# A change to a kernel

A Trainium2 kernel in Tile. Each change is traced through the code before it is run; then its result is given, and at the end why.

## The inputs

From the reference program:

~~~python
D_MODEL = 2048
BATCH = 1
SEQ = 256
DEPTH = 2
N_MIXERS = 2
N_MLSTM = (DEPTH + 1) // 2
N_FOX = DEPTH // 2
MLSTM_HEADS = 4
MLSTM_DQK = D_MODEL // (2 * MLSTM_HEADS)
MLSTM_DV = D_MODEL // MLSTM_HEADS
MLSTM_QK = MLSTM_HEADS * MLSTM_DQK
MLSTM_V = MLSTM_HEADS * MLSTM_DV
MLSTM_IN = 2 * MLSTM_QK + 2 * MLSTM_V + 2 * MLSTM_HEADS
MLSTM_CHUNK = 64
GATE_SOFTCAP = 15.0
FOX_HEAD_DIM = 128
FOX_HEADS = D_MODEL // FOX_HEAD_DIM
FOX_IN = 3 * D_MODEL + FOX_HEADS
Q_BLOCK = 128
FFN_MULT = 256
D_FF = ((8 * D_MODEL + 3 * FFN_MULT - 1) // (3 * FFN_MULT)) * FFN_MULT
EPS = 1e-6
kernel_name = "hybrid_mlstm_fox_adaln_trunk"
_drawn_inputs = setup_inputs
def setup_inputs(seed: int = 0) -> dict:
    key = jax.random.key(seed)
    ks = jax.random.split(key, 20)
    f32 = jnp.float32
    nrm = lambda k, shape, s: jax.random.normal(k, shape, f32) * s
    x = nrm(ks[0], (BATCH, SEQ, D_MODEL), 1.0)
    c = nrm(ks[1], (BATCH, D_MODEL), 1.0)
    ada_w = nrm(ks[2], (DEPTH, D_MODEL, 6 * D_MODEL), 0.5 * D_MODEL ** -0.5)
    ada_b = nrm(ks[3], (DEPTH, 6 * D_MODEL), 0.02)
    norm_mix_w = 1.0 + nrm(ks[4], (DEPTH, D_MODEL), 0.05)
    norm_ffn_w = 1.0 + nrm(ks[5], (DEPTH, D_MODEL), 0.05)
    mlstm_w_in = nrm(ks[6], (N_MLSTM, D_MODEL, MLSTM_IN), D_MODEL ** -0.5)
    b_i = nrm(ks[7], (N_MLSTM, MLSTM_HEADS), 0.1)
    b_f = jnp.linspace(3.0, 6.0, MLSTM_HEADS, dtype=f32)[None, :] + nrm(ks[8], (N_MLSTM, MLSTM_HEADS), 0.1)
    mlstm_b_gates = jnp.concatenate([b_i, b_f], axis=-1)
    mlstm_norm_w = 1.0 + nrm(ks[9], (N_MLSTM, MLSTM_V), 0.05)
    mlstm_w_out = nrm(ks[10], (N_MLSTM, MLSTM_V, D_MODEL), MLSTM_V ** -0.5)
    fox_w_in = nrm(ks[11], (N_FOX, D_MODEL, FOX_IN), D_MODEL ** -0.5)
    fox_b_f = 4.0 + nrm(ks[12], (N_FOX, FOX_HEADS), 0.5)
    fox_w_out = nrm(ks[13], (N_FOX, D_MODEL, D_MODEL), D_MODEL ** -0.5)
    ffn_w_gate_up = nrm(ks[14], (DEPTH, D_MODEL, 2 * D_FF), D_MODEL ** -0.5)
    ffn_w_down = nrm(ks[15], (DEPTH, D_FF, D_MODEL), D_FF ** -0.5)
    final_norm_w = 1.0 + nrm(ks[16], (D_MODEL,), 0.05)
    return {"x": x, "c": c, "ada_w": ada_w, "ada_b": ada_b,
            "norm_mix_w": norm_mix_w, "norm_ffn_w": norm_ffn_w,
            "mlstm_w_in": mlstm_w_in, "mlstm_b_gates": mlstm_b_gates,
            "mlstm_norm_w": mlstm_norm_w, "mlstm_w_out": mlstm_w_out,
            "fox_w_in": fox_w_in, "fox_b_f": fox_b_f, "fox_w_out": fox_w_out,
            "ffn_w_gate_up": ffn_w_gate_up, "ffn_w_down": ffn_w_down,
            "final_norm_w": final_norm_w}
def setup_inputs(seed=0):
    import zlib
    import numpy as np
    out = dict(_drawn_inputs(seed))
    spreads = {}
    factors = {'norm_mix_w': 3.048, 'mlstm_norm_w': 6.476, 'fox_b_f': 82.288}
    for name, (base, spread) in spreads.items():
        noise = np.random.default_rng([zlib.crc32(name.encode()), seed]).standard_normal(out[name].shape)
        drawn = base * np.exp(spread * noise) if base else spread * noise
        out[name] = __import__('jax').numpy.asarray(drawn.astype(out[name].dtype))
    for name, factor in factors.items():
        out[name] = (out[name] * factor).astype(out[name].dtype)
    return out
~~~

## The kernel

This version passes the check below. Parts that the changes do not touch are left out, as marked.

~~~python
from contextlib import ExitStack
from itertools import chain
import concourse.bass as bass
import concourse.tile as tile
from concourse import mybir
from concourse._compat import with_exitstack
from concourse.masks import make_identity
F32 = mybir.dt.float32
F32R = mybir.dt.float32r
BF16 = mybir.dt.bfloat16
AF = mybir.ActivationFunctionType
ALU = mybir.AluOpType
AX = mybir.AxisListType
ET = mybir.EngineType
P = 128
T = 256
D = 2048
KT = D // P
DFF = 5632
EPS = 1e-6
X_CUTS = ((0, 4), (4, 8), (8, 12), (12, 15), (15, 16))
NEG = -1e30
QN = (6, 9)
CFG = dict(first=4, pace=(1.0, 1.0, 1.0), n2=4, lr=(0.9, 0.9, 0.95, 1.0, 1.15), sr=0.95, nsplit=11,
    r0=(0.75, 0.7, 0.8, 0.5), fr=0.66, r1=(0.3, 0.3, 0.3, 0.3))
@with_exitstack
def kernel_body(
    ctx: ExitStack,
    tc: tile.TileContext,
    x, c, ada_w, params, w_in, w_gates, b_gates, w_out,
    fox_in, fox_gates, fox_b, fox_out, gate_up, down, final_norm_w, out,
):
    nc = tc.nc
    const = ctx.enter_context(tc.tile_pool(name="const", bufs=1))
    slots = ctx.enter_context(tc.tile_pool(name="slots", bufs=16))
    rawp = ctx.enter_context(tc.tile_pool(name="rawp", bufs=5))
    splitp = ctx.enter_context(tc.tile_pool(name="splitp", bufs=4))
    tmp = ctx.enter_context(tc.tile_pool(name="tmp", bufs=4))
    att = ctx.enter_context(tc.tile_pool(name="att", bufs=1))
    psum = ctx.enter_context(tc.tile_pool(name="psum", bufs=6, space=bass.MemoryType.PSUM))
    aux = ctx.enter_context(tc.tile_pool(name="aux", bufs=2, space=bass.MemoryType.PSUM))
    dram = ctx.enter_context(tc.tile_pool(name="dram", bufs=4, space=bass.MemoryType.DRAM))
    n_name = [0]
    def nm(s):
        n_name[0] += 1
        return f"{s}_{n_name[0]}"
    def slot(dt=F32):
        return slots.tile([P, 1024], dt, tag="slot", name=nm("slot"))
    def bank():
        return psum.tile([P, 512], F32, tag="mm", name=nm("mm"))
    def abank():
        return aux.tile([P, 512], F32, tag="aux", name=nm("aux"))
    def t512():
        return tmp.tile([P, 512], F32, tag="t512", name=nm("t512"))
    def t256():
        return t512()[:, :T]
    def small(shape, tag, dt=F32, bufs=2):
        return att.tile(shape, dt, tag=tag, name=nm(tag), bufs=bufs)
    ident = const.tile([P, P], F32, name="ident")
    make_identity(nc, ident)
    identb = const.tile([P, P], BF16, name="identb")
    make_identity(nc, identb)
    ones = const.tile([P, P], F32, name="ones")
    nc.gpsimd.memset(ones, 1.0)
    eps_t = const.tile([P, 1], F32, name="eps_t")
    nc.gpsimd.memset(eps_t, EPS)
    sel = const.tile([96, 16], BF16, name="sel")
    nc.gpsimd.memset(sel, 0.0)
# ... lines 69 to 73 left out
    mask = const.tile([P, P], BF16, name="mask")
    nc.gpsimd.memset(mask, 0.0)
    nc.gpsimd.affine_select(
        out=mask, in_=mask, pattern=[[-1, P]], compare_op=ALU.is_ge,
        fill=NEG, base=0, channel_multiplier=1,
    )
    crow = slot()[:1, :]
    crow2 = slot()[:1, :]
    nc.scalar.dma_start(crow, c[:, :1024])
    nc.scalar.dma_start(crow2, c[:, 1024:])
    prm = const.tile([P, 272], F32, name="prm")
    bg_m = const.tile([64, 1], F32, name="bg_m")
    nc.vector.memset(bg_m, 0.0)
    nc.gpsimd.dma_start(bg_m[0:4, :], b_gates[0, 0:4][:, None])
    nc.gpsimd.dma_start(bg_m[32:36, :], b_gates[0, 4:8][:, None])
    bg_f = const.tile([16, 1], F32, name="bg_f")
    nc.gpsimd.dma_start(bg_f, fox_b[0][:, None])
    mods = [const.tile([P, 96], F32, name=f"mods{i}") for i in range(2)]
    acc = [const.tile([P, 96], F32, name=f"acc{i}") for i in range(2)]
    g_raw = const.tile([P, KT, 8], F32, name="g_raw")
    junk0 = const.tile([P, 1], F32, name="junk0")
    R = const.tile([P, T], F32, name="R")
    X = const.tile([P, 2, D], F32, name="X")
    xs = [slot().rearrange("p (k t) -> p k t", t=T) for _ in range(4)]
    xT = [xs[k // 4][:, k % 4, :] for k in range(KT)]
    hT = const.tile([P, KT, 2 * T], F32R, name="hT")
    start_order = ctx.enter_context(ExitStack())
    start_order.enter_context(tc.manual_schedule(engines={ET.PE, ET.DVE, ET.Activation, ET.SP}))
    for i, (k0, k1) in enumerate(X_CUTS):
        nc.sync.dma_start(xs[k0 // 4][:, k0 % 4 : (k1 - 1) % 4 + 1, :], x[:, k0:k1, :])
        if i == 1:
            nc.sync.dma_start(prm, params)
    nc.gpsimd.dma_start(g_raw, w_gates)
    cs = const.tile([P, D], F32, name="cs")
    nc.vector.memset(junk0, 0.0)
    nc.scalar.activation(junk0, junk0, AF.Silu)
    cps = []
    for i, row in enumerate((crow, crow2)):
        for j in range(2):
            ps = bank()
            nc.tensor.matmul(
                ps, ones[:1, :P], row[:, 512 * j : 512 * (j + 1)], start=True, stop=True
            )
            cps.append(ps)
    def squares(i, eng):
        k0, k1 = X_CUTS[i]
        src = xs[k0 // 4][:, k0 % 4 : (k1 - 1) % 4 + 1, :].rearrange("p k t -> p (k t)")
        s = slot()[:, : (k1 - k0) * T]
        if eng is nc.scalar:
            nc.scalar.square(s, src)
        else:
            nc.vector.tensor_tensor(s, src, src, op=ALU.mult)
        return s
    def cond(i):
        nc.scalar.activation(cs[:, 512 * i : 512 * (i + 1)], cps[i], AF.Silu)
    sq = squares(0, nc.vector)
    s1 = squares(1, nc.scalar)
    cond(0)
    nc.vector.tensor_tensor(sq, sq, s1, op=ALU.add)
    s2 = squares(2, nc.scalar)
    cond(1)
    nc.vector.tensor_tensor(sq, sq, s2, op=ALU.add)
    s3 = squares(3, nc.scalar)
    s_end = squares(4, nc.scalar)
    cond(2)
    nc.vector.tensor_tensor(sq[:, : 3 * T], sq[:, : 3 * T], s3, op=ALU.add)
    cond(3)
    nw_mix = [prm[:, 0:16], prm[:, 16:32]]
    nw_ffn = [prm[:, 32:48], prm[:, 48:64]]
    nw_hs = prm[:, 64:80]
    adb = [prm[:, 80:176], prm[:, 176:272]]
    SH1, SC1, G1, SH2, SC2, G2 = range(6)
    for layer in range(2):
        for vec, nw in ((SC1, nw_mix), (SC2, nw_ffn)):
            b = adb[layer][:, 16 * vec : 16 * vec + 16]
            nc.vector.scalar_tensor_tensor(
                out=b, in0=b, scalar=1.0, in1=nw[layer], op0=ALU.add, op1=ALU.mult
            )
    def set_mods(layer, vec, k0, n):
        j = slice(16 * vec + k0, 16 * vec + k0 + n)
        m, a, b = mods[layer][:, j], acc[layer][:, j], adb[layer][:, j]
        if vec in (SC1, SC2):
            nw = (nw_mix if vec == SC1 else nw_ffn)[layer][:, k0 : k0 + n]
            if n == 1:
                nc.vector.scalar_tensor_tensor(
                    out=m, in0=a, scalar=nw, in1=b, op0=ALU.mult, op1=ALU.add
                )
                return
            nc.vector.tensor_tensor(m, a, nw, op=ALU.mult)
            a = m
        nc.vector.tensor_tensor(m, a, b, op=ALU.add)
    def ada_tile(layer, vec, k):
        j = 16 * vec + k
        raw = rawp.tile([P, D], F32, tag="raw", name=nm("ada"))
        nc.sync.dma_start(raw, ada_w[layer, j])
        nc.vector.scalar_tensor_tensor(
            out=raw, in0=raw, scalar=1.0, in1=cs, op0=ALU.mult, op1=ALU.mult,
            accum_out=acc[layer][:, j : j + 1],
        )
    background = []
    credit = [0.0]
    done = set()
    def want(layer, *vecs, halves=(0, 1)):
        for q in (q for h in halves for q in (2 * h, 2 * h + 1)):
            for v in vecs:
                background.extend((layer, v, k) for k in range(4 * q, 4 * q + 4))
    pending = []
    def grow_all():
        while pending:
            grow(*pending.pop(0))
    def bg(n):
        credit[0] += n
        while credit[0] >= 1.0 and background:
            credit[0] -= 1.0
            layer, v, k = background.pop(0)
            ada_tile(layer, v, k)
            if k % 4 == 3:
                set_mods(layer, v, k - 3, 4)
                done.add((layer, v, k // 4))
                if v in (G1, G2) and all((layer, v, q) in done for q in range(4)):
                    pending.append((layer, v))
        credit[0] = min(credit[0], 1.0)
    def need(layer, v, q):
        while (layer, v, q) not in done:
            assert background
            bg(1.0)
    steps = []
    later = []
    def settle(n=0):
        while len(later) > n:
            later.pop(0)()
    def drain(n=None):
        if steps:
            settle()
        for _ in range(len(steps) if n is None else min(n, len(steps))):
            steps.pop(0)()
    def tick(n, adv=1):
        drain(adv)
        grow_all()
        bg(n)
    def fetch(w, k0, nk, c0):
        raw = rawp.tile([P, nk, 512], F32, tag="raw", name=nm("raw"))
        nc.sync.dma_start(raw, w[c0 // 512, k0 // 4, :, k0 % 4 : k0 % 4 + nk, :])
        return raw
    def split(raw, j, aside=False):
        if aside:
            hi, lo = (slot(F32R).rearrange("p (k c) -> p k c", c=512) for _ in range(2))
        else:
            hi = splitp.tile([P, 2, 512], F32R, tag="hi", name=nm("hi"))
            lo = splitp.tile([P, 2, 512], F32R, tag="lo", name=nm("lo"))
        nc.scalar.copy(hi, raw[:, j : j + 2, :])
        nc.vector.tensor_tensor(lo, raw[:, j : j + 2, :], hi.bitcast(F32), op=ALU.subtract)
        return [(hi[:, i, :], lo[:, i, :]) for i in range(2)]
    def load_w(w, k0, nk, c0):
        raw = fetch(w, k0, nk, c0)
        return [p for j in range(0, nk, 2) for p in split(raw, j)]
    def mm_b(ps, hi, lo, rhs, first, last):
        def big():
            nc.tensor.matmul(ps, hi, rhs, start=first, stop=last, skip_group_check=True)
        def little():
            nc.tensor.matmul(
                ps[:, T:], lo, rhs[:, :T], start=False, stop=False, skip_group_check=True
            )
        if last:
# ... lines 238 to 242 left out
    def mm_t(ps, hi, lo, act, t, first, last):
        a = act[:, t * P : (t + 1) * P]
        b = act[:, T + t * P : T + (t + 1) * P]
        nc.tensor.matmul(ps, a, hi, start=first, stop=False, skip_group_check=True)
        nc.tensor.matmul(ps, a, lo, start=False, stop=False, skip_group_check=True)
        nc.tensor.matmul(ps, b, hi, start=False, stop=last, skip_group_check=True)
    def mm_a(ps, hi, lo, act, first, last):
        for t in range(2):
            mm_t(ps[t], hi, lo, act, t, first, last)
    def group_b(w, nk, c0, act, evac, bgn, adv=1):
        banks = [bank() for _ in range(4)]
        for k in range(0, nk, 4):
            ws = load_w(w, k, 4, c0)
            for m in range(4):
                cols = slice(m * P, (m + 1) * P)
                for j, (hi, lo) in enumerate(ws):
                    mm_b(
                        banks[m], hi[:, cols], lo[:, cols], act(k + j), k + j == 0, k + j == nk - 1
# ... lines 261 to 265 left out
    def flush():
        while late:
            late.pop(0)()
    def group_a(
        w, c0, act, bgn, adv=1, ka=0, kb=KT, row0=0, seed=None, banks=None, before=None, each=None
    ):
        begun = banks is not None or seed is not None
        if banks is None:
            banks = [bank() for _ in range(2)]
        if seed is not None:
            for t in range(2):
                nc.scalar.copy(banks[t], seed[:, t, :])
        for k in range(ka, kb, 4):
            if before:
                before(k)
            ws = load_w(w, row0 + k, 4, c0)
            flush()
            if each:
                each(k)
            for j, (hi, lo) in enumerate(ws):
                mm_a(banks, hi, lo, act(k + j), not begun and k + j == ka, k + j == kb - 1)
            tick(bgn, adv)
        return banks
    def copy_a(dst, banks):
        for t in range(2):
            nc.scalar.copy(dst[:, t, :], banks[t])
    def turned(src, i):
        ps = abank()
        for j in range(2):
            for t in range(2):
                nc.tensor.transpose(
                    ps[:, j * T + t * P : j * T + (t + 1) * P],
                    src[:, t, (2 * i + j) * P : (2 * i + j + 1) * P], ident,
                )
        return ps.rearrange("p (k t) -> p k t", t=T)
    def total(ps, out, scale=None):
        b = t256()
        nc.scalar.activation(b, ps[:, T:], AF.Copy, scale=1.0 if scale is None else scale)
        if scale is None:
            nc.vector.tensor_tensor(out, ps[:, :T], b, op=ALU.add)
        else:
            nc.vector.scalar_tensor_tensor(
                out=out, in0=ps[:, :T], scalar=scale, in1=b, op0=ALU.mult, op1=ALU.add
            )
    def split_act(src, dst):
        nc.scalar.copy(dst[:, :T], src)
        nc.vector.tensor_tensor(dst[:, T:], src, dst[:, :T].bitcast(F32), op=ALU.subtract)
    def rstd_from(ss, scale):
        r = small([P, 2], "rstd")[:, : ss.shape[1]]
        nc.scalar.activation(r, ss, AF.Sqrt, bias=eps_t, scale=scale)
        nc.vector.reciprocal(r, r)
        return r
    def ready_sqrt(src):
        junk = small([P, 1], "warm")
        nc.scalar.square(junk, src)
        nc.scalar.activation(junk, junk, AF.Sqrt)
    def norm_tile(k, layer, sc, sh):
        a = mods[layer][:, 16 * sc + k : 16 * sc + k + 1]
        b = mods[layer][:, 16 * sh + k : 16 * sh + k + 1]
        t1 = t256()
        nc.vector.scalar_tensor_tensor(
            out=t1, in0=xT[k], scalar=a, in1=R, op0=ALU.mult, op1=ALU.mult
        )
        dst = hT[:, k, :]
        nc.scalar.activation(dst[:, :T], t1, AF.Identity, bias=b)
        nc.vector.scalar_tensor_tensor(
            out=dst[:, T:], in0=t1, scalar=b, in1=dst[:, :T].bitcast(F32),
            op0=ALU.add, op1=ALU.subtract,
        )
    def h_act(k):
        return hT[:, k, :]
    rows = {}
    def grow(layer, vec):
        ps = abank()
        cols = mods[layer][:, 16 * vec : 16 * vec + 16]
        nc.tensor.transpose(ps[:16, :P], cols, ident)
        g = t512()[:16, :P]
        nc.scalar.copy(g, ps[:16, :P])
        flat = dram.tile([16, P], F32, tag="row", name=nm("row"))
        nc.gpsimd.dma_start(flat, g)
        if (layer, vec) == (1, G2):
            dst = [cs]
        else:
            dst = [slot() for _ in range(2)]
        src = flat.rearrange("a b -> (a b)")
        n = D // len(dst)
        for i, d in enumerate(dst):
            nc.gpsimd.dma_start(d, src[n * i : n * (i + 1)][None, :].to_broadcast([P, n]))
        rows[layer, vec] = [
            d[:, 512 * i : 512 * (i + 1)] for d in dst for i in range(n // 512)
        ]
    class Residual:
        def __init__(self, layer, g, last):
            for q in range(4):
                need(layer, g, q)
            grow_all()
            self.G, self.last = rows[layer, g], last
            if last:
                self.ss = small([P, 2, 4], "ss")
        def __call__(self, i, t, ps, squared=True):
            m = t512()
            cols = X[:, t, 512 * i : 512 * (i + 1)]
            nc.vector.tensor_tensor(m, ps, self.G[i], op=ALU.mult)
            nc.vector.tensor_tensor(cols, cols, m, op=ALU.add)
            if self.last and squared:
                self.square(i, t)
        def square(self, i, t):
            nc.scalar.activation(
                t512(), X[:, t, 512 * i : 512 * (i + 1)], AF.Square,
                accum_out=self.ss[:, t, i : i + 1],
            )
        def both(self, i, banks):
            for t in range(2):
                self(i, t, banks[t])
        def before_last(self):
            part = small([P, 2], "part")
            nc.vector.tensor_reduce(
                out=part, in_=self.ss[:, :, 0:3], axis=AX.X, op=ALU.add
            )
            self.bias = small([P, 2], "sbias")
            nc.vector.tensor_scalar(self.bias, part, 1.0 / D, EPS, op0=ALU.mult, op1=ALU.add)
        def rstd(self, t):
            r = small([P, 1], "rstd1")
            nc.scalar.activation(
                r, self.ss[:, t, 3:4], AF.Sqrt, bias=self.bias[:, t : t + 1], scale=1.0 / D
            )
            nc.vector.reciprocal(r, r)
            return r
    class Norm:
        def __init__(self, res, layer, sc, sh):
            self.res, self.layer, self.sc, self.sh = res, layer, sc, sh
            self.r, self.x, self.ps, self.f = {}, {}, {}, {}
        def rstd(self, t):
            self.r[t] = self.res.rstd(t)
        def scale(self, t, q, eng=None):
            if q % 2 == 0:
                self.x[t, q // 2] = slot()
            dst = self.x[t, q // 2][:, 512 * (q % 2) : 512 * (q % 2) + 512]
            src = X[:, t, 512 * q : 512 * (q + 1)]
            if q % 2 == 0:
                nc.vector.tensor_scalar(dst, src, self.r[t], None, op0=ALU.mult)
            else:
                nc.scalar.activation(dst, src, AF.Copy, scale=self.r[t])
        def turn(self, t, q, n=1):
            src = self.x[t, q // 2][:, 512 * (q % 2) : 512 * (q % 2) + 512]
            self.ps[t, q] = []
            for _ in range(n):
                ps = abank()
                for j in range(4):
                    cols = slice(j * P, (j + 1) * P)
                    nc.tensor.transpose(ps[:, cols], src[:, cols], ident)
                self.ps[t, q].append(ps)
        def one(self, dst, ps, q, j, eng):
            k = 4 * q + j
            m = mods[self.layer]
            a = m[:, 16 * self.sc + k : 16 * self.sc + k + 1]
            b = m[:, 16 * self.sh + k : 16 * self.sh + k + 1]
            src = ps[:, j * P : (j + 1) * P]
            if eng is nc.scalar:
                nc.scalar.activation(dst, src, AF.Identity, scale=a, bias=b)
            else:
                nc.vector.tensor_scalar(dst, src, a, b, op0=ALU.mult, op1=ALU.add)
        def high(self, t, q):
            need(self.layer, self.sc, q)
            need(self.layer, self.sh, q)
            self.f[t, q] = f = t512().rearrange("p (k t) -> p k t", t=P)
            for j in range(4):
                self.one(hT[:, 4 * q + j, t * P : (t + 1) * P], self.ps[t, q][0], q, j, nc.scalar)
                self.one(f[:, j, :], self.ps[t, q][1], q, j, nc.vector)
        def low(self, t, q):
            hi = hT[:, 4 * q : 4 * q + 4, t * P : (t + 1) * P]
            lo = hT[:, 4 * q : 4 * q + 4, T + t * P : T + (t + 1) * P]
            nc.vector.tensor_tensor(lo, self.f[t, q], hi.bitcast(F32), op=ALU.subtract)
        def affine(self, t, q):
            need(self.layer, self.sc, q)
            need(self.layer, self.sh, q)
            self.f[t, q] = f = t512().rearrange("p (k t) -> p k t", t=P)
            for j in range(4):
                self.one(
                    f[:, j, :], self.ps[t, q][0], q, j, nc.scalar if q % 2 == 0 else nc.vector
                )
            nc.scalar.copy(hT[:, 4 * q : 4 * q + 4, t * P : (t + 1) * P], f)
            self.low(t, q)
        def rest(self, t, q):
            self.turn(t, q)
            self.affine(t, q)
    def bridge(w, row0, nk, c0, act, res, i, norm, w2, heads, rate=0.0):
        tb = [bank() for _ in range(2)]
        for k in range(0, nk - 8, 4):
# ... lines 455 to 465 left out
        def last(t, *js):
            for j in js:
                mm_t(tb[t], *tail[j], act(nk - 8 + j), t, False, j == 7)
        hb = {c: [bank() for _ in range(2)] for c in heads[:2]}
        def begin(t, n):
            ps = hb[heads[n]][t]
            for j, (hi, lo) in enumerate(head[n]):
                a = h_act(j)[:, t * P : (t + 1) * P]
                nc.tensor.matmul(ps, a, hi, start=j == 0, stop=False, skip_group_check=True)
                nc.tensor.matmul(ps, a, lo, start=False, stop=False, skip_group_check=True)
            for j, (hi, lo) in enumerate(head[n]):
                b = h_act(j)[:, T + t * P : T + (t + 1) * P]
                nc.tensor.matmul(ps, b, hi, start=False, stop=False, skip_group_check=True)
# ... lines 479 to 511 left out
    def carry_on(w2, hb, norm, rate):
        todo = [(0, 2), (1, 2), (0, 3), (1, 3)]
        def each(k):
            if todo:
                norm.rest(*todo.pop(0))
            if todo:
                norm.scale(*todo[0])
        for k in (4, 8):
            for n, (c, banks) in enumerate(hb.items()):
                group_a(w2, c, h_act, rate, ka=k, kb=k + 4, banks=banks, each=each if n < 2 else None)
    def scratch(n):
        tiles = []
        def get():
            if not tiles:
                sl = slot()
                tiles.extend(sl[:n, T * i : T * (i + 1)] for i in range(4))
            return tiles.pop(0)
        return get
    def log_sigmoid(xv, new):
        e, u = new(), new()
        nc.scalar.activation(e, xv, AF.Abs)
        nc.scalar.activation(e, e, AF.Exp, scale=-1.0)
        nc.vector.tensor_scalar(u, e, 1.0, None, op0=ALU.add)
        nc.vector.scalar_tensor_tensor(
            out=e, in0=u, scalar=-1.0, in1=e, op0=ALU.add, op1=ALU.subtract
        )
        nc.scalar.activation(u, u, AF.Ln)
# ... lines 539 to 543 left out
    def split3(u, n, new):
        u3 = att.tile([96, T], BF16, tag="u3", name=nm("u3"), bufs=1)
# ... lines 546 to 549 left out
        nc.vector.tensor_copy(p, u)
        nc.scalar.copy(u3[0:n, :], p)
        nc.vector.tensor_tensor(r, u, p, op=ALU.subtract)
        nc.vector.tensor_copy(p2, r)
        nc.scalar.copy(u3[32 : 32 + n, :], p2)
        nc.vector.tensor_tensor(r, r, p2, op=ALU.subtract)
        nc.scalar.copy(u3[64 : 64 + n, :], r)
        return u3
    def gate_weights(raw, pieces):
        ws = []
        for k in range(0, KT, 8):
            g = slot(F32R).rearrange("p (k c) -> p k c", c=P)
            nc.gpsimd.memset(g.bitcast(F32), 0.0)
            s = 0
            for at, m in pieces:
                src = raw[:, k : k + 8, s : s + m]
                hi = g[:, :, at : at + m]
                nc.scalar.copy(hi, src)
                nc.vector.tensor_tensor(
                    g[:, :, 64 + at : 64 + at + m], src, hi.bitcast(F32), op=ALU.subtract
                )
                s += m
            for j in range(8):
                ws.append(g[:, j, :])
        return ws
    def gate_rows(gw, n, new):
        ps = bank()
        for k in range(KT):
            nc.tensor.matmul(ps, gw[k], h_act(k), start=k == 0, stop=k == KT - 1)
        g = new()[:n, :]
        b = new()[:n, :]
        nc.scalar.copy(b, ps[64 : 64 + n, :T])
        nc.vector.tensor_tensor(b, ps[:n, T:], b, op=ALU.add)
        nc.vector.tensor_tensor(g, ps[:n, :T], b, op=ALU.add)
        return g
    causal = ((0, P), (T, 2 * T))
    def logits(u3, h, ps, stop):
        nc.tensor.matmul(
            ps.rearrange("p (t s) -> p t s", t=2), sel[:, h : h + 1].to_broadcast([96, P]),
            u3[:, None, :].to_broadcast([96, 2, T]),
            start=True, stop=False, skip_group_check=True,
        )
        nc.tensor.matmul(
            ps.rearrange("p (b s) -> p b s", b=4)[:, 0::3, :], identb,
            mask[:, None, :].to_broadcast([P, 2, P]),
            start=False, stop=stop, skip_group_check=True,
        )
    packed = ((0, P), (P, 3 * P))
    def x_block(t, j):
        ps = abank()
        for i in range(4):
            nc.tensor.transpose(
                ps[:, i * P : (i + 1) * P], xT[4 * j + i][:, t * P : (t + 1) * P], ident
            )
        nc.scalar.copy(X[:, t, 512 * j : 512 * (j + 1)], ps)
    ready_sqrt(eps_t)
    x_block(0, 0)
    ssb = bank()
    parts = [sq[:, T * i : T * (i + 1)] for i in range(4)] + [s_end]
    for t in range(2):
        for i, src in enumerate(parts):
            nc.tensor.matmul(
                ssb[:, t : t + 1], src[:, t * P : (t + 1) * P], ones[:, :1],
                start=i == 0, stop=i == len(parts) - 1,
            )
    r0 = small([P, 2], "rstd")
    nc.scalar.activation(r0, ssb[:, :2], AF.Sqrt, bias=eps_t, scale=1.0 / D)
    x_block(1, 0)
    def row_scale():
        nc.vector.reciprocal(r0, r0)
        dg = t256().rearrange("p (t c) -> p t c", t=2)
        nc.vector.tensor_tensor(
            dg, ident[:, None, :].to_broadcast([P, 2, P]), r0[:, :, None].to_broadcast([P, 2, P]),
            op=ALU.mult,
        )
        ps = bank()
        nc.tensor.matmul(ps[:, :T], ones, dg, start=True, stop=True)
        nc.scalar.copy(R, ps[:, :T])
        for t in range(2):
            x_block(t, 1)
    w = w_in
    COLS = [2048 + 512 * i for i in range(8)] + [0, 1024, 512, 1536]
    SP = [None] * 12
    FIRST, N2 = CFG["first"], CFG["n2"]
    full = {}
    def norm_full(k):
        a = mods[0][:, 16 * SC1 + k : 16 * SC1 + k + 1]
        b = mods[0][:, 16 * SH1 + k : 16 * SH1 + k + 1]
        t1 = t256()
        nc.vector.scalar_tensor_tensor(
            out=t1, in0=xT[k], scalar=a, in1=R, op0=ALU.mult, op1=ALU.mult
        )
        full[k] = f = t256()
        nc.scalar.activation(f, t1, AF.Identity, bias=b)
        split_act(f, hT[:, k, :])
    def early():
        for k in range(KT):
            for vec in (SC1, SH1):
                ada_tile(0, vec, k)
                if k == 0 and vec == SC1:
                    row_scale()
                set_mods(0, vec, k, 1)
                if vec == SC1:
                    yield
            if k < 4:
                norm_full(k)
            else:
                norm_tile(k, 0, SC1, SH1)
            at[0] = k + 1
            yield
    at = [0]
    gen = early()
    def upto(k):
        while at[0] < k:
            next(gen)
    owe = [0.0]
    def pace(n):
        owe[0] += n
        while owe[0] >= 1.0:
            owe[0] -= 1.0
            next(gen, None)
    vbanks = [[bank(), bank()] if i < 3 else [abank(), abank()] for i in range(FIRST)]
    for k in range(4):
        upto(k + 1)
        for i in range(0, FIRST, 2):
            raw = slot()
            for h in range(2):
                nc.sync.dma_start(
                    raw[:, 512 * h : 512 * (h + 1)], w[COLS[i + h] // 512, 0, :, k, :]
                )
            for h in range(2):
                for t in range(2):
                    nc.tensor.matmul(
                        vbanks[i + h][t], full[k][:, t * P : (t + 1) * P],
                        raw[:, 512 * h : 512 * (h + 1)], start=k == 0, stop=k == 3,
                    )
    start_order.close()
    for t in range(2):
        for j in (2, 3):
            steps.append(lambda t=t, j=j: x_block(t, j))
    def keep(i, banks, func=AF.Copy):
        if SP[i] is None:
            SP[i] = slot().rearrange("p (t c) -> p t c", t=2)
        for t in range(2):
            nc.scalar.activation(SP[i][:, t, :], banks[t], func)
    for i in range(FIRST):
        later.append(lambda i=i: keep(i, vbanks[i]))
    def unit(i, ka, kb, rate, func=AF.Copy, adv=1):
        if len(later) > 2:
            settle(2)
        banks = [bank() for _ in range(2)]
        seeded = SP[i] is not None
        if seeded:
            for t in range(2):
                nc.scalar.copy(banks[t], SP[i][:, t, :])
        for k in range(ka, kb, 4):
            upto(k + 4)
            ws = load_w(w, k, 4, COLS[i])
            settle(1)
            for j, (hi, lo) in enumerate(ws):
                mm_a(banks, hi, lo, h_act(k + j), not seeded and k + j == ka, k + j == kb - 1)
            if at[0] < KT:
                if ka == 4:
                    drain(1)
                pace(rate)
            else:
                tick(rate, adv)
        later.append(lambda: keep(i, banks, func))
    PACE = CFG["pace"]
    settle(2)
    for i in range(FIRST, 12):
        unit(i, 0, 4, PACE[0])
    for i in range(12):
        unit(i, 4, 8, PACE[1])
    for i in range(N2):
        unit(i, 8, 12, PACE[2])
    upto(KT)
    start = [12 if i < N2 else 8 for i in range(12)]
    LR = CFG["lr"]
    want(0, G1)
    want(0, SC2, SH2, halves=(0,))
    gw = gate_weights(g_raw, [(0, 4), (32, 4)])
    unit(0, start[0], KT, LR[0])
    new64, new = scratch(64), scratch(4)
    g = gate_rows(gw, 64, new64)
    nc.scalar.activation(g, g, AF.Identity, bias=bg_m)
    nc.scalar.activation(g, g, AF.Tanh, scale=1.0 / 15.0)
    li = new()
    nc.vector.tensor_scalar(li, g[0:4, :], 15.0, None, op0=ALU.mult)
    fp = new()
    nc.scalar.activation(fp, g[32:36, :], AF.Copy, scale=15.0)
    lf = log_sigmoid(fp, new)
    cb, one = new(), new()
    nc.gpsimd.memset(one, 1.0)
    nc.vector.tensor_tensor_scan(
        out=cb, data0=one, data1=lf, initial=0.0, op0=ALU.mult, op1=ALU.add
    )
    nc.vector.tensor_tensor(li, li, cb, op=ALU.subtract)
    M = new()
# ... lines 749 to 752 left out
    nc.gpsimd.memset(negs, 0.0)
    nc.vector.tensor_scalar(negs[0:4, :], M, -1.0, None, op0=ALU.mult)
    nc.vector.tensor_tensor(cb, cb, M, op=ALU.add)
    nc.scalar.activation(negs[32:36, :], cb, AF.Copy, scale=-1.0)
    u3 = split3(li, 4, new)
    negT = small([P, 2, 64], "negT", bufs=1)
    em = small([P, 2, 4], "em", bufs=1)
    def gate_cols():
        ps = abank()
        for t in range(2):
            nc.tensor.transpose(
                ps[:, 64 * t : 64 * t + 64], negs[:, t * P : (t + 1) * P], ident[:64, :64]
            )
        nc.vector.tensor_copy(negT, ps[:, :128].rearrange("p (t c) -> p t c", t=2))
        nc.scalar.activation(em, negT[:, :, 32:36], AF.Exp)
    y = [None] * 8
    def act_tile(lst, k):
        return lst[k // 2][:, k % 2, :]
    def new_act():
        return slot(F32R).rearrange("p (k t) -> p k t", t=2 * T)
    def weights_t(W, WT):
        ps = abank()
        for i in range(3):
            cols = slice(i * P, (i + 1) * P)
            nc.tensor.transpose(ps[:, cols], W[:, cols], ident)
        nc.scalar.copy(WT, ps[:, : 3 * P])
    def mlstm_head(hd, q, k):
        st = {}
        def scores():
            U = abank()
            logits(u3, hd, U, True)
            buf = slot()
            W = buf[:, : 3 * P]
# ... lines 786 to 791 left out
            S = abank()
# ... lines 793 to 813 left out
        def flip():
            weights_t(st["W"], st["WT"])
        def mix():
# ... lines 817 to 821 left out
            for t in range(2):
                H = abank()
# ... lines 824 to 862 left out
    def interleave(*lists):
        return [f for fs in zip(*lists) for f in fs]
    def keep_t(c0, bgn, scale=None, adv=1, layer_w=0):
        if layer_w == 0:
            i = COLS.index(c0)
# ... lines 868 to 870 left out
            def flip():
                for i in range(2):
                    nc.scalar.copy(o[:, 2 * i : 2 * i + 2, :], turned(sp, i))
# ... lines 874 to 899 left out
    def project_out(wo, res, bgn, adv, upto, norm, w2, heads):
        act = lambda k: act_tile(y, k)
        for i in range(3):
            res.both(i, group_a(
                wo, 512 * i, act, bgn, adv, before=lambda k: drain() if k >= upto else None
            ))
        return bridge(wo, 0, KT, 1536, act, res, 3, norm, w2, heads)
# ... lines 907 to 909 left out
    def pair(t):
        return t.rearrange("p (t c) -> p t c", t=2)
    def ffn(layer, begun, norm, rates, nsplit=0, srate=0.0, nxt=None):
# ... lines 913 to 915 left out
        part = {}
# ... lines 917 to 923 left out
        for n, c0 in enumerate(cols[:nsplit]):
# ... lines 925 to 939 left out
        rate = rates[0]
        def column(c0):
            seed = part.pop(c0, None)
            banks = begun.pop(c0, None)
            ka = 12 if banks else 8 if seed is not None else 0
            return group_a(wgu, c0, h_act, rate, ka=ka, seed=seed, banks=banks)
# ... lines 946 to 955 left out
            def flip(i):
                acts[first + i] = dst = new_act()
                ps = turned(sg, i)
                nc.scalar.copy(dst[:, :, :T], ps)
                nc.vector.tensor_tensor(
                    dst[:, :, T:], ps, dst[:, :, :T].bitcast(F32), op=ALU.subtract
                )
# ... lines 963 to 979 left out
    def to_fox(wd, row0, nk, act, res):
        nonlocal norm
        norm = Norm(res, 1, SC1, SH1)
        return bridge(wd, row0, nk, 1536, act, res, 3, norm, fox_in, [2 * D + 512 * i for i in range(3)])
# ... lines 984 to 991 left out
    def fox_head(hd, q, k):
        st = {}
        def scores():
            S = abank()
# ... lines 996 to 1004 left out
            W = buf[:, : 3 * P]
# ... lines 1006 to 1021 left out
        def flip():
            weights_t(st["W"], st["WT"])
        def mix():
            v, WT = vals[hd // 4][:, :, hd % 4 * P : (hd % 4 + 1) * P], st["WT"]
            if hd % 2 == 0:
                y[hd // 2] = new_act()
            O = abank()
            nc.tensor.matmul(
                O[:, :T], v[:, 0, :], WT[:, :T], start=True, stop=False, skip_group_check=True
            )
            nc.tensor.matmul(
                O[:, P:T], v[:, 1, :], WT[:, T:], start=False, stop=True, skip_group_check=True
            )
            split_act(O[:, :T], act_tile(y, hd))
        return [scores, flip, mix]
    def keep_v(banks):
        v = pair(slot())
        copy_a(v, banks)
        return v
    FR = CFG["fr"]
# ... lines 1042 to 1048 left out
    nc.scalar.activation(g, g, AF.Identity, bias=bg_f)
# ... lines 1050 to 1052 left out
    nc.vector.tensor_tensor_scan(
        out=cum, data0=one, data1=lf, initial=0.0, op0=ALU.mult, op1=ALU.add
    )
    nc.vector.tensor_scalar(cum, cum, -1.0, None, op0=ALU.mult)
    u3 = split3(cum, 16, new)
    for i in range(4):
# ... lines 1059 to 1064 left out
        drain()
        steps.extend(interleave(*[
            fox_head(4 * i + j, q[:, j, :], k[:, j, :]) for j in range(4)
        ]))
    res = Residual(1, G1, True)
    norm = Norm(res, 1, SC2, SH2)
    begun = project_out(fox_out, res, FR, 2, 12, norm, gate_up[1], [0, DFF, 512])
    def finish(wd, row0, nk, act, res):
        fw = [slot() for _ in range(2)]
        for i in range(2):
            nc.sync.dma_start(
                fw[i],
                final_norm_w[1024 * i : 1024 * (i + 1)][None, :].to_broadcast([P, 1024]),
            )
        fo = [[slot() for _ in range(2)] for _ in range(2)]
        def cut(buf, i):
            return buf[i // 2][:, 512 * (i % 2) : 512 * (i % 2) + 512]
        banks = [bank() for _ in range(2)]
        for k in range(0, nk - 8, 4):
            ws = load_w(wd, row0 + k, 4, 1536)
            for t in range(2):
                nc.vector.tensor_tensor(
                    cut(fo[t], k // 4), X[:, t, 128 * k : 128 * k + 512], cut(fw, k // 4),
                    op=ALU.mult,
                )
            for j, (hi, lo) in enumerate(ws):
                mm_a(banks, hi, lo, act(k + j), k + j == 0, False)
        ready_sqrt(eps_t)
        res.before_last()
        pairs = []
        for k in (nk - 8, nk - 4):
            pairs.extend((p, k + j) for j, p in enumerate(load_w(wd, row0 + k, 4, 1536)))
        for t in range(2):
            for (hi, lo), k in pairs:
                mm_t(banks[t], hi, lo, act(k), t, False, k == nk - 1)
            res(3, t, banks[t])
            r = res.rstd(t)
            for j in range(2):
                for c in range(2):
                    o = cut(fo[t], 2 * j + c)
                    if j + c == 2:
                        nc.vector.scalar_tensor_tensor(
                            out=o, in0=X[:, t, 1536:], scalar=r, in1=cut(fw, 3),
                            op0=ALU.mult, op1=ALU.mult,
                        )
                    elif c == 0:
                        nc.scalar.activation(o, o, AF.Copy, scale=r)
                    else:
                        nc.vector.tensor_scalar(o, o, r, None, op0=ALU.mult)
                nc.sync.dma_start(
                    out[0, t * P : (t + 1) * P, 1024 * j : 1024 * (j + 1)], fo[t][j]
                )
    ffn(1, begun, norm, CFG["r1"], nxt=finish)
_OUTS = [((1, 256, 2048), 'float32')]
def _laid_out(inputs):
    import numpy as np
    a = {k: np.asarray(v) for k, v in inputs.items()}
    def tiles(w):
        k, n = w.shape
        return w.reshape(k // 512, 4, P, n // 512, 512).transpose(3, 0, 2, 1, 4)
    def columns(v):
        return v.reshape(-1, P).T
    def gates(w):
        return w[:, 6144:].reshape(KT, P, -1).transpose(1, 0, 2)
    w_in, fox = a["mlstm_w_in"][0], a["fox_w_in"][0]
    return {
        "x": a["x"][0].reshape(T, KT, P).transpose(2, 1, 0),
        "c": a["c"],
        "ada_w": a["ada_w"].transpose(0, 2, 1).reshape(2, 96, P, D),
        "params": np.concatenate(
            [columns(a[n]) for n in ("norm_mix_w", "norm_ffn_w", "mlstm_norm_w", "ada_b")], axis=1
        ),
        "w_in": tiles(w_in[:, :6144]),
        "w_gates": gates(w_in),
        "b_gates": a["mlstm_b_gates"],
        "w_out": tiles(a["mlstm_w_out"][0]),
        "fox_in": tiles(fox[:, :6144]),
        "fox_gates": gates(fox),
        "fox_b": a["fox_b_f"],
        "fox_out": tiles(a["fox_w_out"][0]),
        "gate_up": np.stack([tiles(w) for w in a["ffn_w_gate_up"]]),
        "down": np.stack([tiles(w) for w in a["ffn_w_down"]]),
        "final_norm_w": a["final_norm_w"],
    }
def kernel(**inputs):
    import numpy as _np
    import concourse.bacc as _bacc
    import concourse.tile as _tile
# ... lines 1153 to 1156 left out
    for name, a in _laid_out(inputs).items():
        a = _np.ascontiguousarray(a)
        arrays[f"in_{name}_dram"] = a
        args.append(nc.dram_tensor(f"in_{name}_dram", a.shape, _mybir.dt.from_np(a.dtype), kind="ExternalInput").ap())
    for i, (shape, dtype) in enumerate(_OUTS):
        dt = _mybir.dt.from_np(_np.dtype(dtype))
        args.append(nc.dram_tensor(f"out_{i}_dram", shape, dt, kind="ExternalOutput").ap())
    with _tile.TileContext(nc) as tc:
        kernel_body(tc, *args)
    r = _run(nc, [arrays], core_ids=[0])
    got = tuple(r.results[0][f"out_{i}_dram"] for i in range(len(_OUTS)))
    return got[0]
~~~

## The check

Each version is built for the chip and then run in the instruction-level simulator with its race detector on. The run must end, and the outputs must be finite and agree with the reference within bounds. A version can fail by a data race, a semaphore race, a deadlock, NaN or inf, wrong values, a read of memory that it has not written, or a refusal by the build. The simulator fills memory that was never written with NaN and refuses most reads of bytes that still belong to an earlier tile. Tile gives a tile its slot at its first write; tiles of one tag take their slots in the order in which the code first writes them, while other ready work may be reordered; a deadlock over slots is found when the kernel is built. The race detector takes semaphore waits and drains, with what follows from them, as order. Queue order serves between TensorE's matmuls and transposes, except in the row-tile case below; on another engine it does not order a compute instruction's write after an earlier compute instruction's read, whatever the distance. It also counts as data races, when nothing orders them, two engines on one PSUM bank and 32-partition quadrant, reads included; two matmuls from different row tiles of one tiling mode into one bank and quadrant; and two Pool instructions in which different Q7 cores both read or both write the same 16 partitions, the cores being counted from each operand's start partition. A wait on an engine's compute instruction covers its earlier compute instructions. Most reads of SBUF or PSUM bytes last written under another tensor's name are refused, padding included.

## Change 1, to the kernel above

~~~diff
--- before.py
+++ after.py
@@ -18,7 +18,7 @@
 KT = D // P
 DFF = 5632
 EPS = 1e-6
-X_CUTS = ((0, 4), (4, 8), (8, 12), (12, 15), (15, 16))
+X_CUTS = ((0, 0, 1024), (0, 1024, 2048), (1, 0, 1024), (1, 1024, 1536), (1, 1536, 2048))
 NEG = -1e30
 QN = (6, 9)
 CFG = dict(first=4, pace=(1.0, 1.0, 1.0), n2=4, lr=(0.9, 0.9, 0.95, 1.0, 1.15), sr=0.95, nsplit=11,
@@ -92,20 +92,19 @@
     acc = [const.tile([P, 96], F32, name=f"acc{i}") for i in range(2)]
     g_raw = const.tile([P, KT, 8], F32, name="g_raw")
     junk0 = const.tile([P, 1], F32, name="junk0")
-    R = const.tile([P, T], F32, name="R")
+    ss0 = const.tile([P, 2, 4], F32, name="ss0")
     X = const.tile([P, 2, D], F32, name="X")
-    xs = [slot().rearrange("p (k t) -> p k t", t=T) for _ in range(4)]
-    xT = [xs[k // 4][:, k % 4, :] for k in range(KT)]
     hT = const.tile([P, KT, 2 * T], F32R, name="hT")
     start_order = ctx.enter_context(ExitStack())
     start_order.enter_context(tc.manual_schedule(engines={ET.PE, ET.DVE, ET.Activation, ET.SP}))
-    for i, (k0, k1) in enumerate(X_CUTS):
-        nc.sync.dma_start(xs[k0 // 4][:, k0 % 4 : (k1 - 1) % 4 + 1, :], x[:, k0:k1, :])
+    for i, (t, c0, c1) in enumerate(X_CUTS):
+        nc.sync.dma_start(X[:, t, c0:c1], x[:, t, c0:c1])
         if i == 1:
             nc.sync.dma_start(prm, params)
     nc.gpsimd.dma_start(g_raw, w_gates)
     cs = const.tile([P, D], F32, name="cs")
     nc.vector.memset(junk0, 0.0)
+    nc.vector.memset(ss0, 0.0)
     nc.scalar.activation(junk0, junk0, AF.Silu)
     cps = []
     for i, row in enumerate((crow, crow2)):
@@ -115,28 +114,27 @@
                 ps, ones[:1, :P], row[:, 512 * j : 512 * (j + 1)], start=True, stop=True
             )
             cps.append(ps)
-    def squares(i, eng):
-        k0, k1 = X_CUTS[i]
-        src = xs[k0 // 4][:, k0 % 4 : (k1 - 1) % 4 + 1, :].rearrange("p k t -> p (k t)")
-        s = slot()[:, : (k1 - k0) * T]
+    def square0(i, eng):
+        t, c0, c1 = X_CUTS[i]
+        src = X[:, t, c0:c1]
+        junk = slot()[:, : c1 - c0]
+        col = ss0[:, t, i - 2 * t : i - 2 * t + 1]
         if eng is nc.scalar:
-            nc.scalar.square(s, src)
+            nc.scalar.activation(junk, src, AF.Square, accum_out=col)
         else:
-            nc.vector.tensor_tensor(s, src, src, op=ALU.mult)
-        return s
+            nc.vector.scalar_tensor_tensor(
+                out=junk, in0=src, scalar=1.0, in1=src, op0=ALU.mult, op1=ALU.mult, accum_out=col
+            )
     def cond(i):
         nc.scalar.activation(cs[:, 512 * i : 512 * (i + 1)], cps[i], AF.Silu)
-    sq = squares(0, nc.vector)
-    s1 = squares(1, nc.scalar)
+    square0(0, nc.vector)
     cond(0)
-    nc.vector.tensor_tensor(sq, sq, s1, op=ALU.add)
-    s2 = squares(2, nc.scalar)
+    square0(1, nc.scalar)
     cond(1)
-    nc.vector.tensor_tensor(sq, sq, s2, op=ALU.add)
-    s3 = squares(3, nc.scalar)
-    s_end = squares(4, nc.scalar)
+    square0(2, nc.vector)
+    square0(3, nc.scalar)
     cond(2)
-    nc.vector.tensor_tensor(sq[:, : 3 * T], sq[:, : 3 * T], s3, op=ALU.add)
+    square0(4, nc.scalar)
     cond(3)
     nw_mix = [prm[:, 0:16], prm[:, 16:32]]
     nw_ffn = [prm[:, 32:48], prm[:, 48:64]]
@@ -155,12 +153,13 @@
         if vec in (SC1, SC2):
             nw = (nw_mix if vec == SC1 else nw_ffn)[layer][:, k0 : k0 + n]
             if n == 1:
-                nc.vector.scalar_tensor_tensor(
-                    out=m, in0=a, scalar=nw, in1=b, op0=ALU.mult, op1=ALU.add
-                )
+                nc.scalar.activation(m, a, AF.Identity, bias=b, scale=nw)
                 return
             nc.vector.tensor_tensor(m, a, nw, op=ALU.mult)
             a = m
+        elif n == 1:
+            nc.scalar.activation(m, a, AF.Identity, bias=b)
+            return
         nc.vector.tensor_tensor(m, a, b, op=ALU.add)
     def ada_tile(layer, vec, k):
         j = 16 * vec + k
@@ -323,9 +322,7 @@
         a = mods[layer][:, 16 * sc + k : 16 * sc + k + 1]
         b = mods[layer][:, 16 * sh + k : 16 * sh + k + 1]
         t1 = t256()
-        nc.vector.scalar_tensor_tensor(
-            out=t1, in0=xT[k], scalar=a, in1=R, op0=ALU.mult, op1=ALU.mult
-        )
+        nc.scalar.activation(t1, xT[k // 4][:, k % 4, :], AF.Copy, scale=a)
         dst = hT[:, k, :]
         nc.scalar.activation(dst[:, :T], t1, AF.Identity, bias=b)
         nc.vector.scalar_tensor_tensor(
@@ -595,38 +592,21 @@
             start=False, stop=stop, skip_group_check=True,
         )
     packed = ((0, P), (P, 3 * P))
-    def x_block(t, j):
-        ps = abank()
-        for i in range(4):
-            nc.tensor.transpose(
-                ps[:, i * P : (i + 1) * P], xT[4 * j + i][:, t * P : (t + 1) * P], ident
-            )
-        nc.scalar.copy(X[:, t, 512 * j : 512 * (j + 1)], ps)
     ready_sqrt(eps_t)
-    x_block(0, 0)
-    ssb = bank()
-    parts = [sq[:, T * i : T * (i + 1)] for i in range(4)] + [s_end]
-    for t in range(2):
-        for i, src in enumerate(parts):
-            nc.tensor.matmul(
-                ssb[:, t : t + 1], src[:, t * P : (t + 1) * P], ones[:, :1],
-                start=i == 0, stop=i == len(parts) - 1,
-            )
-    r0 = small([P, 2], "rstd")
-    nc.scalar.activation(r0, ssb[:, :2], AF.Sqrt, bias=eps_t, scale=1.0 / D)
-    x_block(1, 0)
-    def row_scale():
-        nc.vector.reciprocal(r0, r0)
-        dg = t256().rearrange("p (t c) -> p t c", t=2)
-        nc.vector.tensor_tensor(
-            dg, ident[:, None, :].to_broadcast([P, 2, P]), r0[:, :, None].to_broadcast([P, 2, P]),
-            op=ALU.mult,
-        )
-        ps = bank()
-        nc.tensor.matmul(ps[:, :T], ones, dg, start=True, stop=True)
-        nc.scalar.copy(R, ps[:, :T])
+    tot = small([P, 2], "part")
+    nc.vector.tensor_reduce(out=tot, in_=ss0, axis=AX.X, op=ALU.add)
+    r0 = rstd_from(tot, 1.0 / D)
+    xT = {}
+    def x_quad(q):
+        xn = slot().rearrange("p (t c) -> p t c", t=2)
         for t in range(2):
-            x_block(t, 1)
+            nc.scalar.activation(
+                xn[:, t, :], X[:, t, 512 * q : 512 * (q + 1)], AF.Copy, scale=r0[:, t : t + 1]
+            )
+        xT[q] = slot().rearrange("p (k t) -> p k t", t=T)
+        for i in range(2):
+            nc.scalar.copy(xT[q][:, 2 * i : 2 * i + 2, :], turned(xn, i))
+    x_quad(0)
     w = w_in
     COLS = [2048 + 512 * i for i in range(8)] + [0, 1024, 512, 1536]
     SP = [None] * 12
@@ -635,19 +615,15 @@
     def norm_full(k):
         a = mods[0][:, 16 * SC1 + k : 16 * SC1 + k + 1]
         b = mods[0][:, 16 * SH1 + k : 16 * SH1 + k + 1]
-        t1 = t256()
-        nc.vector.scalar_tensor_tensor(
-            out=t1, in0=xT[k], scalar=a, in1=R, op0=ALU.mult, op1=ALU.mult
-        )
         full[k] = f = t256()
-        nc.scalar.activation(f, t1, AF.Identity, bias=b)
+        nc.scalar.activation(f, xT[0][:, k, :], AF.Identity, bias=b, scale=a)
         split_act(f, hT[:, k, :])
     def early():
         for k in range(KT):
+            if k and k % 4 == 0:
+                x_quad(k // 4)
             for vec in (SC1, SH1):
                 ada_tile(0, vec, k)
-                if k == 0 and vec == SC1:
-                    row_scale()
                 set_mods(0, vec, k, 1)
                 if vec == SC1:
                     yield
@@ -684,9 +660,6 @@
                         raw[:, 512 * h : 512 * (h + 1)], start=k == 0, stop=k == 3,
                     )
     start_order.close()
-    for t in range(2):
-        for j in (2, 3):
-            steps.append(lambda t=t, j=j: x_block(t, j))
     def keep(i, banks, func=AF.Copy):
         if SP[i] is None:
             SP[i] = slot().rearrange("p (t c) -> p t c", t=2)
@@ -1128,7 +1101,7 @@
         return w[:, 6144:].reshape(KT, P, -1).transpose(1, 0, 2)
     w_in, fox = a["mlstm_w_in"][0], a["fox_w_in"][0]
     return {
-        "x": a["x"][0].reshape(T, KT, P).transpose(2, 1, 0),
+        "x": a["x"][0].reshape(2, P, D).transpose(1, 0, 2),
         "c": a["c"],
         "ada_w": a["ada_w"].transpose(0, 2, 1).reshape(2, 96, P, D),
         "params": np.concatenate(
~~~

### Trace

1. Hunks in order.
- `X_CUTS` becomes (t, c0, c1) triples.
- `R` and the four `xs` slots go. `ss0` [P,2,4] arrives, and x is loaded by DMA straight into `X`.
- `squares` becomes `square0`, with a slot as junk and a column of `ss0` as accumulator output.
- `set_mods` with n == 1 moves to ScalarE.
- `norm_tile` reads `xT[k // 4][:, k % 4, :]` with `scale=a`.
- `x_block`, `ssb`, `row_scale` and `R` go. `tot` (tag "part"), `r0` (tag "rstd") and `x_quad` arrive; `x_quad` takes two "slot" tiles and two "aux" banks.
- `norm_full` reads `xT[0]`.
- `early` calls `x_quad(k // 4)` at k = 4, 8, 12.
- The four `x_block` steps after `start_order.close()` go.
- The host layout of x changes.

2. Layout and load. `reshape(2, P, D).transpose(1, 0, 2)` gives [P, 2, D], token t*128+p. The cuts cover t=0 as 0..1024 and 1024..2048, and t=1 as 0..1024, 1024..1536 and 1536..2048. All of `X` is written, and it is read under its own name. Closed.

3. Are the squares complete and their columns written? `col = ss0[:, t, i - 2 * t : ...]` gives i=0,1 → t=0 columns 0,1, and i=2,3,4 → t=1 columns 0,1,2. The rest are zero from `nc.vector.memset(ss0, 0.0)`, which is traced before them. `tensor_reduce` over X sums four columns into `tot` [P,2], and `rstd_from(tot, 1.0 / D)` takes the square root with bias `eps_t`, then the reciprocal. Each row's sum sits on its own partition, as needed. Closed by the memset line.

4. Is the ScalarE `set_mods` legal? `activation(m, a, AF.Identity, bias=b, scale=nw)` has [P,1] operands, and the Trainium skill's ScalarE page gives func(scale*in+bias) with per-partition pointers. For SC1, b was turned into (b+1)*nw earlier, so a*nw + b is the same value as before. Fine.

5. Are the numbers of `norm_tile` kept? `x_quad` scales rows by `r0`, with tokens on partitions, and `turned` transposes to features on partitions. In `turned(xn, i)`, j picks block 2i+j, and the copy fills `xT[q][:, 2*i : 2*i+2, :]`. Feature tile k = 4q + 2i + j, which agrees with `xT[k // 4][:, k % 4, :]`. The row factor is therefore included, and only `scale=a` and `bias=b` remain. Values hold.

6. Start-up banks. `cps` takes four of six "mm" banks and is freed by `cond(0..3)`. `x_quad(0)` writes two aux banks and copies them out at once. The first writes of `vbanks` come after that: i = 0, 1, 2 use six mm banks, and `[abank(), abank()] if` i is 3 uses both aux banks (`bufs=2`). Inside the manually ordered region, k = 0..3 only runs `upto(1)`..`upto(4)`. After `upto(4)` the generator is parked at the last `yield` of k = 3, so `x_quad(1)` has not run. No trouble up to `start_order.close()`.

7. When does `x_quad(1)` run, and who holds the aux banks then? `later` receives keep(0), keep(1), keep(2), keep(3). `settle(2)` pops 0 and 1. The first `unit` is i = FIRST = 4, with ka=0, kb=4:
- `len(later) > 2` is false (keep(2) and keep(3) remain).
- `upto(4)` does nothing, since at[0] = 4.
- After `load_w`, `settle(1)` pops keep(2); keep(3) remains.
- The matmuls are traced.
- at[0] = 4 < 16, so `pace(1.0)` makes owe 1.0 and calls `next(gen)` once. The generator enters k = 4, where `if k and k % 4 == 0: x_quad(k // 4)` traces `x_quad(1)`.
- Then keep(4) is appended.

Only in `unit(5)` does `settle(1)` trace keep(3). So `x_quad(1)` stands before keep(3) in the code, while `vbanks[3]` holds both aux banks.

8. Can the scheduler get past this by running keep(3) early? The manual order is closed, so ready work may move. The transposes of `turned(xn, 0)` need an aux slot. Both slots wait for keep(3), the reader of `vbanks[3]`. keep(3) is ScalarE work on finished matmuls, so the question is whether it is free to go ahead.

9. What does keep(3) write? `if SP[i] is None: SP[i] = slot()...`. SP[3] is None, because unit 3 has not run at this point, so keep(3) makes the first write of a new "slot" tile. In the code's order, the "slot" tiles are xn of `x_quad(1)`, then `xT[1]`, then SP[3]. Tiles of one tag are first written in code order, so SP[3] cannot be written before `xT[1]`. The first write of `xT[1]` is `nc.scalar.copy(xT[q][:, 2*i : ...], turned(xn, i))`, which reads the aux bank the transposes fill.

10. The cycle: the transposes into the new aux tile wait for release of a bank of `vbanks[3]`. Release waits for keep(3). keep(3) waits for the first write of `xT[1]`, which precedes SP[3] in tag "slot". That write waits for the transposes. Free slots among the 16 do not help, since order, not space, binds.

11. Did the removed steps matter? Formerly the late `x_block(t, j)` were in `steps`, drained in `unit` only `if ka == 4`, after keep(3) had been traced. `x_block` also wrote `X`, a const tile, and not a slot. Both protections are gone with the hunk.

12. Could half of keep(3) suffice? It reads `vbanks[3][0]` for t=0 first, but that activation is itself the first write of SP[3]. Freeing either bank needs a write into SP[3]. The cycle stands.

13. Remaining places, briefly. `r0` has tag "rstd" with bufs 2 and is last read in `x_quad(3)`. `tot` is [P,2], the shape of `part`. `norm_full` reads `xT[0]`, filled before the loop. No reader of `R` appears in printed lines; the left-out lines of `bridge`, `ffn`, `mlstm_head` and others are not guessed at. No race is seen in these.

14. Weighing. Arithmetic, layout and operand legality hold. The only fault found is the wait cycle between the two aux banks and the "slot" order at `x_quad(1)`. It rests on printed lines alone, holds on every schedule, and is met while Tile assigns slots, before any simulation. The forecast is a deadlock found by the build.

Verdict before the run: it deadlocks (chance of passing: 5 in 100).

### Result

The version deadlocked.

~~~text
DeadlockException: Deadlock detected!
Tile u3_1676_9215 (needed by I-9216, InstMemset from kernel.py::543) is waiting for a slot of tag 'u3' of pool 'att' (bufs=1); all of that tag's slots are held by u3_288_1553.
Tile aux_59_356 (needed by I-357, InstMatmult from kernel.py::295) is waiting for a slot of tag 'aux' of pool 'aux' (bufs=2); all of that tag's slots are held by aux_25_200, aux_26_201.
Tile mm_81_462 (needed by I-477, InstMatmult from kernel.py::245) is waiting for a slot of tag 'mm' of pool 'psum' (bufs=6); all of that tag's slots are held by mm_49_313, mm_50_314, mm_62_372, mm_63_373, mm_72_419, mm_73_420.
Tile hi_103_556 (needed by I-558, InstTensorCopy from kernel.py::223) is waiting for a slot of tag 'hi' of pool 'splitp' (bufs=4); all of that tag's slots are held by hi_84_466, hi_86_470, hi_94_513, hi_96_517.
Tile ada_150_791 (needed by I-792, InstDMACopy from kernel.py::167) is waiting for a slot of tag 'raw' of pool 'rawp' (bufs=5); all of that tag's slots are held by raw_102_554, raw_112_601, raw_121_644, raw_131_693, raw_144_754.
If the tiles on a line above must be live at the same time, raise bufs= for their tag or give some of them another tag.
  line 1137, in kernel: with _tile.TileContext(nc) as tc:
~~~

## Trying a fix

Steps 7 to 10 found it: aux_59_356, written by I-357 at line 295 in `turned`, waits for aux_25_200 and aux_26_201, the banks of `vbanks[3]`. The repair is to trace keep(3) before `x_quad(1)`; `early` is the one place that knows when.

~~~diff
--- before.py
+++ after.py
@@ -622,4 +622,5 @@
         for k in range(KT):
             if k and k % 4 == 0:
+                settle()
                 x_quad(k // 4)
             for vec in (SC1, SH1):
~~~

At k = 4 `settle()` traces keep(3), so SP[3] takes its slot before xn and `xT[1]`, and both aux banks come free. At k = 8 and 12 it only brings finished units' keeps forward. At these calls slots peak at twelve SP tiles, one xn and two `xT` tiles, 15 of 16. The mm and u3 waits look like consequences of the same cycle; a fault in later code that the deadlock hid is the remaining risk. Chance of passing: 88 in 100.

The patched version passed the check.

The run confirms that tracing the pending keeps before `x_quad` removes the deadlock, and that no later fault was hidden behind it; the patched version was not run on a chip. The patch cures the fault and keeps the whole change. The call for k = 4 is the one needed; at k = 8 and 12 it puts keep(11) and keep(7) earlier in the code, which no run tested alone. "`early` is the one place that knows when" is false: `settle()` for `settle(2)` before the first `unit` loop also traces keep(3) in time.

## Why change 1 failed

The deciding rule is the stated one that tiles of one tag are first written in the order in which the code writes them. `keep` takes its `slot()` only when it is traced, so deferring it also moves its tile back in the tag, and free slots do not help.

Before the change, `x_block` wrote `X`, a const tile, and `drain` called `settle()` before it ran any waiting step.

On a chip. The build stops while the instructions are being ordered, so no program exists and nothing reaches a chip.

The trace in hindsight. The forecast was right, and by the real cause. Steps 7, 9 and 10 decided it, and they hold: where keep(3) stands when `x_quad(1)` is traced, the order inside tag "slot", and the wait that closes through the aux banks.

The failing run and the patched version together settle the question put in step 8: the scheduler cannot bring keep(3) forward by itself, while tracing it earlier in the code is enough. That the arithmetic of steps 3 to 5 holds is supported by the patched version, which keeps those lines and passes. Step 13 set aside left-out lines without guessing at them.

To carry over. When a deferred evacuation takes its destination slot only when traced, and new code placed before it needs the PSUM banks it frees and also first writes slots of the same tag, follow both orders together: a tag with free slots can still close a cycle.
